# A change to a kernel

A Trainium2 kernel in Tile. Each change is traced through the code before it is run; then its result is given, and at the end why.

## The inputs

From the reference program:

~~~python
D_MODEL = 1024
BATCH = 1
SEQ = 256
DEPTH = 2
MLA_HEADS = 8
MLA_NOPE_DIM = 64
MLA_ROPE_DIM = 32
MLA_V_DIM = 64
MLA_Q_LORA = 256
MLA_KV_LORA = 128
ROPE_THETA = 10000.0
FOX_HEADS = 8
FOX_HEAD_DIM = 64
Q_BLOCK = 128
D_FF = 3584
N_EXPERTS = 8
TOP_K = 2
RMS_EPS = 1e-6
MLA_WIDTH = MLA_HEADS * MLA_V_DIM
FOX_WIDTH = FOX_HEADS * FOX_HEAD_DIM
MLA_QK_DIM = MLA_NOPE_DIM + MLA_ROPE_DIM
IN_WIDTHS = (MLA_Q_LORA, MLA_KV_LORA, MLA_ROPE_DIM, FOX_WIDTH, FOX_WIDTH, FOX_WIDTH, FOX_HEADS, D_MODEL, D_MODEL)
IN_COLS = sum(IN_WIDTHS)
N_DENSE = (DEPTH + 1) // 2
N_MOE = DEPTH // 2
kernel_name = "hybrid_mla_fox_gated_moe_adaln"
_drawn_inputs = setup_inputs
def setup_inputs(seed: int = 0) -> dict:
    key = jax.random.key(seed)
    ks = iter(jax.random.split(key, 40))
    def nrm(shape, scale):
        return jax.random.normal(next(ks), shape, jnp.float32) * scale
    def gain(shape):
        return 1.0 + nrm(shape, 0.02)
    x = nrm((BATCH, SEQ, D_MODEL), 1.0)
    c = nrm((BATCH, D_MODEL), 1.0)
    offsets = jax.random.randint(next(ks), (BATCH, 1), 0, 2048, dtype=jnp.int32)
    positions = offsets + jnp.arange(SEQ, dtype=jnp.int32)[None, :]
    return {
        "x": x,
        "c": c,
        "positions": positions,
        "ada_w": nrm((DEPTH, 2, D_MODEL, 3 * D_MODEL), 0.5 * D_MODEL ** -0.5),
        "ada_b": nrm((DEPTH, 2, 3 * D_MODEL), 0.02),
        "norm_mix_g": gain((DEPTH, D_MODEL)),
        "norm_ffn_g": gain((DEPTH, D_MODEL)),
        "w_in": nrm((DEPTH, D_MODEL, IN_COLS), D_MODEL ** -0.5),
        "b_forget": jax.random.uniform(next(ks), (DEPTH, FOX_HEADS), jnp.float32, 1.0, 4.0),
        "q_norm_g": gain((DEPTH, MLA_Q_LORA)),
        "w_uq": nrm((DEPTH, MLA_Q_LORA, MLA_HEADS * MLA_QK_DIM), MLA_Q_LORA ** -0.5),
        "kv_norm_g": gain((DEPTH, MLA_KV_LORA)),
        "w_ukv": nrm((DEPTH, MLA_KV_LORA, MLA_HEADS * (MLA_NOPE_DIM + MLA_V_DIM)), MLA_KV_LORA ** -0.5),
        "w_branch_mla": nrm((DEPTH, MLA_WIDTH, D_MODEL), MLA_WIDTH ** -0.5),
        "w_branch_fox": nrm((DEPTH, FOX_WIDTH, D_MODEL), FOX_WIDTH ** -0.5),
        "w_out": nrm((DEPTH, D_MODEL, D_MODEL), D_MODEL ** -0.5),
        "dense_w_gate": nrm((N_DENSE, D_MODEL, D_FF), D_MODEL ** -0.5),
        "dense_w_up": nrm((N_DENSE, D_MODEL, D_FF), D_MODEL ** -0.5),
        "dense_w_down": nrm((N_DENSE, D_FF, D_MODEL), D_FF ** -0.5),
        "moe_w_router": nrm((N_MOE, D_MODEL, N_EXPERTS), D_MODEL ** -0.5),
        "moe_w_gate": nrm((N_MOE, N_EXPERTS, D_MODEL, D_FF), D_MODEL ** -0.5),
        "moe_w_up": nrm((N_MOE, N_EXPERTS, D_MODEL, D_FF), D_MODEL ** -0.5),
        "moe_w_down": nrm((N_MOE, N_EXPERTS, D_FF, D_MODEL), D_FF ** -0.5),
        "final_norm_g": gain((D_MODEL,)),
    }
def setup_inputs(seed=0):
    import zlib
    import numpy as np
    out = dict(_drawn_inputs(seed))
    spreads = {}
    factors = {'norm_mix_g': 8.0,
     'norm_ffn_g': 3.563,
     'q_norm_g': 8.0,
     'kv_norm_g': 8.0,
     'final_norm_g': 2.908}
    for name, (base, spread) in spreads.items():
        noise = np.random.default_rng([zlib.crc32(name.encode()), seed]).standard_normal(out[name].shape)
        drawn = base * np.exp(spread * noise) if base else spread * noise
        out[name] = __import__('jax').numpy.asarray(drawn.astype(out[name].dtype))
    for name, factor in factors.items():
        out[name] = (out[name] * factor).astype(out[name].dtype)
    return out
~~~

## The kernel

This version passes the check below. Parts that the changes do not touch are left out, as marked.

~~~python
from contextlib import ExitStack, contextmanager
import concourse.bass as bass
import concourse.tile as tile
from concourse import mybir
from concourse._compat import with_exitstack
F32 = mybir.dt.float32
F32R = mybir.dt.float32r
BF16 = mybir.dt.bfloat16
I32 = mybir.dt.int32
AF = mybir.ActivationFunctionType
OP = mybir.AluOpType
AX = mybir.AxisListType
P = 128
D = 1024
KT = D // P
S = 256
NT = S // P
# ... lines 18 to 21 left out
NE = 8
# ... lines 23 to 36 left out
FA = 1
PLACES = [["c", 0, 1, 2, 4, 6], [8, 10]]
GK0 = 4
WD = 20
WB = 8
WC = 0
# ... lines 43 to 48 stand in the diff
        self.zero = zero
class Work:
    def __init__(self, fn):
        self.fn = fn
@with_exitstack
def trunk(
# ... lines 55 to 59 left out
    moe_w_router, moe_w_gate, moe_w_up, moe_w_down, final_norm_g,
    out,
):
    nc = tc.nc
    PSUM = bass.MemoryType.PSUM
    cst = ctx.enter_context(tc.tile_pool(name="cst", bufs=1))
    wp = ctx.enter_context(tc.tile_pool(name="wp", bufs=1))
    sm = ctx.enter_context(tc.tile_pool(name="sm", bufs=2))
    ps = ctx.enter_context(tc.tile_pool(name="ps", bufs=1, space=PSUM))
    dr = ctx.enter_context(tc.tile_pool(name="dr", bufs=1, space=bass.MemoryType.DRAM))
    def pA():
        return ps.tile([P, 512], F32, tag="A", name="pA", bufs=4)
    def pB():
        return ps.tile([P, 512], F32, tag="B", name="pB", bufs=4)
    mm = nc.tensor.matmul
    act = nc.scalar.activation
    stt = nc.vector.scalar_tensor_tensor
    tt = nc.vector.tensor_tensor
    ts = nc.vector.tensor_scalar
    ENG = mybir.EngineType
    NOSYNC = mybir.DependencyInfo(mybir.DependencyClass.NoSync, mybir.DependencyReason.DATA)
    @contextmanager
    def in_order(*engines):
        had = {i.name for i in nc.cur_bb.bb.instructions}
        yield
        last = {}
        for i in nc.cur_bb.bb.instructions:
            if i.name in had or i.engine not in engines:
                continue
            if i.engine in last:
                tc.add_manual_dep(i, last[i.engine].name, NOSYNC, reason="in_order")
            last[i.engine] = i
    def bcast_rows(ap, n):
        return bass.AP(tensor=ap.tensor, offset=ap.offset, ap=[[0, P]] + [list(d) for d in ap.ap][-n:])
    class Stream:
        def __init__(self):
            self.chunks = []
            self.items = []
            self.nd = 0
            self.ni = 0
            self.out = []
            self.popped = 0
            self.deferred = []
            self.slots = [(wp, "raw", RAW_BUFS)] * RAW_BUFS
# ... lines 104 to 112 stand in the diff
            if self.nd >= len(self.chunks):
                return
            ch = self.chunks[self.nd]
            self.nd += 1
            ch["once"] = once is not None
            pool, tag, bufs = once or self.slots[self.turn % len(self.slots)]
            self.turn += once is None
            t = pool.tile([P, 2048], F32, tag=tag, name="raw", bufs=bufs)
            ch["tile"] = t
            for dst, src in ch["loads"]:
                nc.sync.dma_start(dst(t), src)
        def prime(self):
            for n in range(RAW_BUFS):
                self.dma()
                if n == 0:
                    nc.sync.dma_start(posi, bcast_rows(positions[0], 1))
                if n == 1:
                    nc.sync.dma_start(prm2[0:4, :], q_norm_g.rearrange("l (b p) -> (l b) p", p=P))
                    nc.sync.dma_start(prm2[4:6, :], kv_norm_g)
# ... lines 132 to 141 stand in the diff
                    order.enter_context(tc.issue_after(ins))
                rest = self.step_()
            if after is not None:
                return rest
            with ExitStack() as order:
                for ins in self.gates:
                    order.enter_context(tc.issue_after(ins))
                rest()
        def step_(self):
            ch, it, last = self.items[self.ni]
            self.ni += 1
            raw = ch["tile"]
            if isinstance(it, Work):
                it.fn(raw)
            else:
                hi = wp.tile([P, 2048], F32R, tag="hi", name="hi", bufs=HL_BUFS)
                lo = wp.tile([P, 2048], F32R, tag="lo", name="lo", bufs=HL_BUFS)
# ... lines 159 to 164 left out
            def rest():
# ... lines 166 to 171 left out
        def run_deferred(self, force=False):
            rest = []
# ... lines 174 to 191 left out
        def pop(self):
            self.run_deferred()
            self.popped += 1
            while len(self.out) < self.popped + HL_BUFS - 1 and self.ni < len(self.items):
                self.step()
            return self.out[self.popped - 1]
    W = Stream()
    full = lambda n=2048: (lambda t: t[:, :n])
    grid = lambda n, k=KT, a=0, b=None: (
        lambda t: t[:, :k * n].rearrange("p (k f) -> p k f", f=n)[:, :, a:n if b is None else b])
    rows = lambda w: w.rearrange("(k p) f -> p k f", p=P)
    def chunk_ws(w, a, n=256):
        W.chunk([(grid(n, w.shape[0] // P), rows(w[:, a:a + n]))], [Unit([(full(w.shape[0] // P * n),) * 2])])
    def chunk_wm(w, a):
        for h in range(2):
            W.chunk([(grid(512, 4), rows(w[512 * h:512 * h + 512, a:a + 512]))], [Unit([(full(),) * 2])])
# ... lines 208 to 213 stand in the diff
        raw_f = lambda t: t[:, KT * 160:KT * 168].rearrange("p (k f) -> p k f", f=8)
        dst = lambda a, b: grid(256, KT, a, b)
        parts = [(dst(0, 128), raw_a(0, 128)), (dst(128, 136), raw_f),
                 (dst(160, 176), raw_a(144, 160)), (dst(176, 192), raw_a(128, 144)),
                 (dst(192, 224), raw_a(128, 160)), (dst(224, 256), raw_a(128, 160))]
        W.chunk([(raw_a(0, 160), rows(w_in[l][:, 256:416])), (raw_f, rows(w_in[l][:, 1952:1960]))],
                [Unit(parts, zero=dst(136, 160))])
    def chunk_lora(l):
        raw_q = lambda a, b: (lambda t: t[:, :1536].rearrange("p (k h f) -> p k h f", k=2, h=H)[:, :, :, a:b])
        dst = lambda a, b: (lambda t: t[:].rearrange("p (k h f) -> p k h f", k=2, h=H)[:, :, :, a:b])
        W.chunk([(grid(768, 2), rows(w_uq[l]))],
                [Unit([(dst(0, 96), raw_q(0, 96)), (dst(96, 112), raw_q(80, 96)), (dst(112, 128), raw_q(64, 80))])])
        W.chunk([(full(1024), w_ukv[l])],
                [Unit([(lambda t, b=b: t[:, b * 512:b * 512 + 512].rearrange("p (h f) -> p h f", f=HD),
                        grid(P, H, b * HD, b * HD + HD)) for b in range(2)])])
    def chunk_ada(l, i, j, fn):
# ... lines 230 to 232 left out
    xp = ctx.enter_context(tc.tile_pool(name="xp", bufs=1))
    pre_cm = tc.tile_pool(name="pre", bufs=1, reuse_waits="tile")
# ... lines 235 to 238 left out
    prm = pre.tile([P, P], F32, tag="junk", name="prm", bufs=2)
    prm2 = pre.tile([P, P], F32, tag="junk", name="prm2", bufs=2)[0:6]
# ... lines 241 to 252 left out
    ident = cst.tile([P, P], F32, name="ident")
    ts(ident, jp, 0.0, None, op0=OP.is_equal)
# ... lines 255 to 274 left out
    gate_b = {}
    accs = {}
    def ada_acc(raw, h):
        w3 = grid(512, 4)(raw)
        if h == 0:
            accs[0] = sm.tile([P, 512], F32, tag="acc", name="acc")
        a = accs[0]
        for k in range(4):
            s_ = sc[:, 4 * h + k:4 * h + k + 1]
# ... lines 284 to 288 left out
    def ada_sum(p, a, start=True):
        for b in range(4):
            mm(p[:, b:b + 1], a[:, b * P:b * P + P], ones[:, 0:1], start=start and b == 0, stop=b == 3,
               skip_group_check=True)
# ... lines 293 to 304 left out
    def ada_first(l, i, j):
        def fn(raw, h):
            if h == 0:
                ada_acc(raw, h)
                return
            p = pA()
            w3 = grid(512, 4)(raw)
            for k in range(4):
                mm(p, sc[:, 4 + k:5 + k].to_broadcast([P, P]), w3[:, k, :], start=(k == 0), stop=False)
            mm(p, ones, accs[0], start=False, stop=True)
            cols = sm.tile([P, 4], F32, tag="cols", name="cols")
            for b in range(4):
                junk = pre.tile([P, P], F32, tag="junk", name="junk", bufs=2)
                stt(junk, p[:, b * P:b * P + P], 1.0, ident, op0=OP.mult, op1=OP.mult, accum_out=cols[:, b:b + 1])
            ada_take(l, i, j, cols)
        return fn
    def ada_fn(l, i, j):
        def fn(raw, h):
            a = ada_acc(raw, h)
            if h == 1:
                W.defer(2, lambda: ada_cols(l, i, j, a))
        return fn
    def ada_bcast_fn(l, i, j):
        def fn(raw, h):
            a = ada_acc(raw, h)
            def take(p):
                o = (j - 4) * 512
                tt(gate_b["g"][:, o:o + 512], p, gate_b["b"][:, o:o + 512], op=OP.add)
            if h == 1:
                W.hold(a, take, lambda p, a_: mm(p, ones, a_, start=True, stop=True))
# ... lines 335 to 337 left out
    for l in range(DEPTH):
        early = [(l, 0, 4), (l, 0, 5)]
        rest = [(l, 1, j) for j in (2, 3, 0, 1)]
# ... lines 341 to 369 left out
        if l == 0:
# ... lines 371 to 373 left out
            for i in range(14):
                chunk_ws(dense_w_gate[0], i * 256)
                chunk_ws(dense_w_up[0], i * 256)
                if extra and i >= FA:
                    e = extra.pop(0)
                    chunk_ada(*e, ada_fn(*e) if len(extra) > 1 else ada_bcast_fn(*e))
                if (i >= 2 and i % 2 == 0) or i == 13:
# ... lines 381 to 393 stand in the diff
    nc.vector.memset(sgn, 1.0)
    nc.vector.memset(sgn[64:80], -1.0)
    nc.vector.memset(sgn[96:112], -1.0)
    pt = pB()
    mm(pt[:, 0:2], invr[:].rearrange("o a b -> o (a b)"), ones[0:1, 0:2], start=True, stop=True)
    invc = pre.tile([P, 1], F32, name="invc")
    nc.vector.tensor_copy(invc, pt[:, 0:1])
    def rope_tables(pool):
        ang = pool.tile([P, S], F32, tag="yh0", name="ang")
        kk = pool.tile([P, S], F32, tag="yl0", name="kk")
        nc.vector.tensor_copy(kk, posi)
        ts(ang, kk, invc, None, op0=OP.mult)
        ts(kk, ang, 1.0 / TWO_PI, None, op0=OP.mult)
        ts(kk, kk, MAGIC, None, op0=OP.add)
        ts(kk, kk, -MAGIC, None, op0=OP.add)
        for cc in (C1, C2, C3):
            stt(ang, kk, -cc, ang, op0=OP.mult, op1=OP.add)
        ts(ang, ang, 3.1415925, -3.1415925, op0=OP.min, op1=OP.max)
        act(kk, ang, AF.Sin, scale=0.5)
        act(trig[:, 2, :], ang, AF.Sin)
        tt(kk, kk, kk, op=OP.mult)
# ... lines 415 to 427 left out
    sqr = wp.tile([P, 2048], F32R, tag="hi", name="hi", bufs=HL_BUFS)
# ... lines 429 to 432 left out
    hl_cm = tc.tile_pool(name="hl", bufs=1, reuse_waits="tile")
    hl = hl_cm.__enter__()
    class Sums:
# ... lines 436 to 439 left out
        def add(self, k):
            sq = sm.tile([P, S], F32, tag="sq", name="sq", bufs=3)
# ... lines 442 to 464 left out
    def norm_of(sums, between=None, cols=True, first=None):
        if first is None:
# ... lines 467 to 471 left out
            first = p[:, 0:4:2]
# ... lines 473 to 506 left out
        y = sm.tile([P, 512], F32, tag="acc", name="rmy")
# ... lines 508 to 516 left out
        _, r = norm_of(pss, W.late_pe) if isinstance(pss, Sums) else pss
# ... lines 518 to 535 left out
        mm(o, wh, xh, start=start, stop=False, **kw)
        mm(o, wh, xl, start=False, stop=False, **kw)
        mm(o, wl, xh, start=False, stop=stop, **kw)
    def wm3(o, wh, wl, xh, xl, start, stop):
        mm(o, xh, wh, start=start, stop=False)
        mm(o, xh, wl, start=False, stop=False)
        mm(o, xl, wh, start=False, stop=stop)
    def unit_ws(o, u, xh, xl, kts=KT, n=256, m0=0):
# ... lines 544 to 560 left out
    def mixer(l, pss, router=None):
        with tc.tile_pool(name=f"me{l}", bufs=1, reuse_waits="tile") as me, \
                tc.tile_pool(name=f"mx{l}", bufs=1, reuse_waits="tile") as mx, \
                tc.tile_pool(name=f"mw{l}", bufs=2, reuse_waits="tile") as mw:
# ... lines 565 to 656 left out
            yh = {b: mx.tile([P, 4, S], F32R, tag=f"yh{b}", name="yh") for b in range(2)}
            yl = {b: mx.tile([P, 4, S], F32R, tag=f"yl{b}", name="yl") for b in range(2)}
# ... lines 659 to 766 left out
            pss = Sums((6, 7))
# ... lines 768 to 778 left out
    def dense(pss):
        with tc.tile_pool(name="ff", bufs=2, reuse_waits="tile") as fp:
            hh, hL = modulate(0, 1, pss)
            yp = [pB() for _ in range(4)]
            def down(prev, u, first, last):
                ah, al = prev
                h3 = u[0][:].rearrange("p (a f) -> p a f", f=D)
                l3 = u[1][:].rearrange("p (a f) -> p a f", f=D)
                for a in range(2):
                    for m in range(KT):
                        o = yp[m // 2][:, (m % 2) * S:(m % 2) * S + S]
                        f = slice(m * P, m * P + P)
                        ws3(o, h3[:, a, f], l3[:, a, f], ah[:, a, :], al[:, a, :],
                            first and a == 0 and m % 2 == 0, last and a == 1 and m % 2 == 1, skip_group_check=True)
            q = []
            nd = 0
            for i in range(14):
                if i == 0:
                    pg, pu = two_ws(hh, hL)
                else:
                    pg, pu = pA(), pA()
                    unit_ws(pg, W.pop(), hh, hL)
                sl = fp.tile([P, 512], F32, tag="sl", name="sl")
# ... lines 802 to 805 left out
                ah = fp.tile([P, 2, S], F32R, tag="ah", name="ah", bufs=4)
                al = fp.tile([P, 2, S], F32R, tag="al", name="al", bufs=4)
# ... lines 808 to 816 left out
            for m in range(KT):
                stt(xT[:, m, :], yp[m // 2][:, (m % 2) * S:(m % 2) * S + S], mod[0][1][:, 16 + m:17 + m], xT[:, m, :],
                    op0=OP.mult, op1=OP.add)
                pss2.add(m)
            return pss2
    def moe(l, pss):
        with tc.tile_pool(name="rx", bufs=1, reuse_waits="tile") as rx, \
                tc.tile_pool(name="mo", bufs=1, reuse_waits="tile") as mo, \
                tc.tile_pool(name="mv", bufs=2, reuse_waits="tile") as mv, ExitStack() as late:
            once = tc.tile_pool(name="once", bufs=1, reuse_waits="tile")
            W.widen(rx, RAWX_BUFS, once.__enter__())
            mt = None
            h1 = mo.tile([P, NT, D], F32R, tag="h1", name="h1")
            h2 = mo.tile([P, NT, D], F32R, tag="h2", name="h2")
            XG = {}
            OHM = {}
            def onehot(e):
                oh = mv.tile([P, NT, 2 * P], F32R, tag="oh", name="oh")
                for t in range(NT):
# ... lines 836 to 856 stand in the diff
                    for hp in (h1, h2):
# ... lines 858 to 876 stand in the diff
            def split2(t, g):
# ... lines 878 to 884 stand in the diff
                nc.scalar.copy(lgs[0:8], pl[0:8, 0:S])
                for t in range(NT):
                    for g in range(2):
                        p = pA()
                        for k in range(4):
# ... lines 890 to 896 stand in the diff
            with in_order(ENG.PE, ENG.Activation, ENG.DVE):
                rc, pm = norm_of(pss, between, cols=False)
                for t in range(NT):
                    stt(L[:, t, :], pt[:, 8 * t:8 * t + 8], rc[:, t:t + 1], tb, op0=OP.mult, op1=OP.add)
                order = [(t, g) for g in range(2) for t in range(NT)]
                for o in order:
                    split1(*o)
                x2 = xp.tile([P, NT, D], F32, tag="xT", name="x2")
                def keep(t, g):
                    nc.scalar.copy(x2[:, t, g * 512:g * 512 + 512], xp_[t, g])
                finish, weigh = routing(mo, L, pm)
                split2(0, 0)
                keep(0, 0)
                finish()
# ... lines 911 to 923 stand in the diff
                a = e % 2
# ... lines 925 to 1025 stand in the diff
                act(junk[0], x2[:, 0, h[0]], AF.Square, accum_out=fs[:, 0, 0:1])
                for t, g in ((1, 0), (1, 1), (0, 1)):
                    stt(junk[1], x2[:, t, h[g]], 1.0, x2[:, t, h[g]], op0=OP.mult, op1=OP.mult,
                        accum_out=fs[:, t, g:g + 1])
                tt(fs[:, :, 2], fs[:, :, 0], fs[:, :, 1], op=OP.add)
                act(fs[:, :, 2], fs[:, :, 2], AF.Sqrt, bias=epsc, scale=1.0 / D)
                tt(x2[:, 1, h[0]], x2[:, 1, h[0]], gfin[:, h[0]], op=OP.mult)
                nc.vector.reciprocal(fs[:, :, 3], fs[:, :, 2])
                stt(x2[:, 0, h[0]], x2[:, 0, h[0]], fs[:, 0, 3:4], gfin[:, h[0]], op0=OP.mult, op1=OP.mult)
                nc.sync.dma_start(out[0, 0:P, h[0]], x2[:, 0, h[0]])
                act(x2[:, 1, h[0]], x2[:, 1, h[0]], AF.Copy, scale=fs[:, 1, 3:4])
                nc.scalar.dma_start(out[0, P:2 * P, h[0]], x2[:, 1, h[0]])
                for t in range(NT):
                    stt(x2[:, t, h[1]], x2[:, t, h[1]], fs[:, t, 3:4], gfin[:, h[1]], op0=OP.mult, op1=OP.mult)
                    nc.sync.dma_start(out[0, t * P:t * P + P, h[1]], x2[:, t, h[1]])
# ... lines 1041 to 1046 stand in the diff
    nc.gpsimd.iota(before, pattern=[[0, NT], [-1, NE], [1, NE]], base=0, channel_multiplier=0,
                   allow_small_or_imprecise_dtypes=True)
    ts(before, before, 0.0, 1.0, op0=OP.is_ge, op1=OP.add)
    idr = cst.tile([P, P], F32R, name="idr")
    nc.scalar.activation(idr, ident, AF.Copy)
    tri = cst.tile([P, P], BF16, name="tri")
    ts(tri, jp, 0.0, None, op0=OP.is_gt)
    onb = cst.tile([P, P], BF16, name="onb")
    nc.vector.memset(onb, 1.0)
    wr = cst.tile([P, KT, NE], F32, name="wr")
    tb = cst.tile([P, NE], F32, name="tb")
    gate_b["g"] = cst.tile([P, D], F32, name="gateb")
    gate_b["b"] = gate_b["g"]
    def routing(mo, L, p):
        tag = lambda n, w=NE, dt=F32: mo.tile([P, NT, w], dt, tag=n, name=n)
        four = lambda n: sm.tile([P, NT, NE, NE], F32, tag="sq", name=n, bufs=3)
# ... lines 1063 to 1065 left out
        tt(gt, lo_, le_, op=OP.is_gt)
        tt(ge, lo_, le_, op=OP.is_ge)
        tt(gt, gt, ge, op=OP.add)
        tt(gt, gt, before, op=OP.is_ge)
        n = tag("rn")
        nc.vector.tensor_reduce(n, gt, axis=AX.X, op=OP.add)
        msk = tag("msk", NE, BF16)
        ts(msk, n, 2.0, None, op0=OP.is_lt)
        mm(p[:, 0:8], tri, msk[:, 0, :], start=True, stop=True)
        mm(p[:, 8:16], onb, msk[:, 0, :], start=True, stop=False)
        mm(p[:, 8:16], tri, msk[:, 1, :], start=False, stop=True)
        mm(p[:, 16:24], onb, msk[:, 0, :], start=True, stop=False)
        mm(p[:, 16:24], onb, msk[:, 1, :], start=False, stop=True)
        a = tag("rd")
        most = mo.tile([P, 16], F32, tag="most", name="most")[:, 0:1]
        ts(a, msk, -1000.0, 1000.0, op0=OP.mult, op1=OP.add)
# ... lines 1082 to 1087 stand in the diff
            nc.vector.tensor_reduce(m[:, :, 0:1], L, axis=AX.X, op=OP.max)
            tt(comb, L, bc(0), op=OP.subtract)
            act(comb, comb, AF.Exp)
            tt(comb, comb, msk, op=OP.mult)
            nc.vector.tensor_reduce(m[:, :, 1:2], comb, axis=AX.X, op=OP.add)
            nc.vector.reciprocal(m[:, :, 1:2], m[:, :, 1:2])
# ... lines 1094 to 1102 stand in the diff
                wd = moe_w_down[0][bass.ds(i, 1)].rearrange("o f d -> (o f) d")
# ... lines 1104 to 1121 stand in the diff
                        k = 2 * g + a
                        n = 0
                        for t in range(NT):
                            for hp in (h1, h2):
                                mm(p[:, a * S:a * S + P], hp[:, t, k * P:k * P + P], oh[:, t, 0:P],
# ... lines 1127 to 1138 stand in the diff
                    for w in (wg, wu):
                        p = pA()
                        for half in range(2):
# ... lines 1142 to 1149 stand in the diff
                    tt(sl, sl, gu[1], op=OP.mult)
# ... lines 1151 to 1160 stand in the diff
                        for k in range(2):
# ... lines 1162 to 1170 stand in the diff
                    nc.vector.tensor_copy(tab[:, :, 0:NE - 1], mvd[:, :, 0:NE - 1])
    pss = norm_of(None, first=xsum)
    for n in range(10):
        W.step()
        if n == 3:
            warm(WD)
        if n == 0:
            pt = pA()
            nc.tensor.transpose(pt[:, 0:128], prm, ident)
            nc.scalar.copy(prmc, pt[:, 0:128])
    pt = pA()
    nc.tensor.transpose(pt[:, 128:134], prm2, ident[:6, :6])
    nc.scalar.copy(prmc2, pt[:, 128:134])
    pss = mixer(0, pss)
    with tc.issue_after(W.gates[0]):
# ... lines 1186 to 1188 left out
    pss = dense(pss)
# ... lines 1190 to 1200 left out
    pss = mixer(1, pss, router)
# ... lines 1202 to 1208 left out
def kernel(**inputs):
# ... lines 1210 to 1216 left out
    for name in _INS:
        a = _np.ascontiguousarray(inputs[name])
        arrays[f"in_{name}_dram"] = a
        args.append(nc.dram_tensor(f"in_{name}_dram", a.shape, _mybir.dt.from_np(a.dtype), kind="ExternalInput").ap())
    for i, (shape, dtype) in enumerate(_OUTS):
        dt = _mybir.dt.from_np(_np.dtype(dtype))
        args.append(nc.dram_tensor(f"out_{i}_dram", shape, dt, kind="ExternalOutput").ap())
# ... lines 1224 to 1228 left out
~~~

## The check

Each version is built for the chip and then run in the instruction-level simulator with its race detector on. The run must end, and the outputs must be finite and agree with the reference within bounds. A version can fail by a data race, a semaphore race, a deadlock, NaN or inf, wrong values, a read of memory that it has not written, or a refusal by the build. The simulator fills memory that was never written with NaN and refuses most reads of bytes that still belong to an earlier tile. Tile gives a tile its slot at its first write; tiles of one tag take their slots in the order in which the code first writes them, while other ready work may be reordered; a deadlock over slots is found when the kernel is built.

## Change 1, to the kernel above

~~~diff
--- before.py
+++ after.py
@@ -43,6 +43,8 @@
 MD = (2, 5)
 LT = 3
 HL_BUFS = 3
+BLOCKS = [(0, 256, 4), (512, 512, 2), (1536, 512, 2), (2560, 512, 2)]
+S0, SG = 64, 32
 class Unit:
     def __init__(self, parts, zero=None):
         self.parts = parts
@@ -104,9 +106,13 @@
             self.turn = 0
             self.held = []
             self.gates = []
+            self.raws = []
+            self.nr = 0
         def chunk(self, loads, items):
             ch = {"loads": loads, "tile": None}
             self.chunks.append(ch)
+            if not items:
+                self.raws.append(ch)
             for k, it in enumerate(items):
                 self.items.append((ch, it, k == len(items) - 1))
         def dma(self, once=None):
@@ -132,10 +138,18 @@
         def widen(self, pool, n, once):
             self.dma((once, "once", 1))
             k = self.turn % len(self.slots)
-            self.slots = [(pool, "rawx", n)] * n + self.slots[k:] + self.slots[:k]
+            more = [(pool, "rawx", n)] * n + [(wp, t, HL_BUFS) for t in ("hi", "lo") for _ in range(HL_BUFS)]
+            self.slots = more + self.slots[k:] + self.slots[:k]
             self.turn = 0
-            for _ in range(n):
+            for _ in more:
                 self.dma()
+        def raw(self):
+            self.nr += 1
+            return self.raws[self.nr - 1]["tile"]
+        def refill(self, n):
+            for ch in self.raws[self.nr - n:self.nr]:
+                if not ch["once"]:
+                    self.dma()
         def step(self, after=None):
             with ExitStack() as order:
                 for ins in self.gates if after is None else after:
@@ -208,6 +222,13 @@
     def chunk_rows(w, r):
         for h in range(2):
             W.chunk([(grid(D, 2), rows(w[r + 256 * h:r + 256 * h + 256, :]))], [Unit([(full(),) * 2])])
+    def chunk_block(e, a, w, k):
+        for r in range(0, D, k * P):
+            for m in (moe_w_gate, moe_w_up):
+                W.chunk([(grid(2 * w, k), rows(m[0, e][r:r + k * P, a:a + 2 * w]))], [])
+    def chunk_down(e, a, w, k):
+        for r in range(a, a + 2 * w, 2 * P):
+            W.chunk([(grid(D, 2), rows(moe_w_down[0, e][r:r + 2 * P, :]))], [])
     def chunk_in_a(l):
         chunk_ws(w_in[l], 0)
         raw_a = lambda a, b: grid(160, KT, a, b)
@@ -381,13 +402,12 @@
                     chunk_rows(dense_w_down[0], (i - 2) // 2 * 512 if i < 13 else 6 * 512)
     last = None
     for e in range(NE):
-        for j in range(7):
-            chunk_wm(moe_w_gate[0, e], j * 512)
-            chunk_wm(moe_w_up[0, e], j * 512)
+        for blk in BLOCKS:
+            chunk_block(e, *blk)
             if last is not None:
-                chunk_rows(moe_w_down[0, last[0]], last[1] * 512)
-            last = (e, j)
-    chunk_rows(moe_w_down[0, last[0]], last[1] * 512)
+                chunk_down(*last)
+            last = (e, *blk)
+    chunk_down(*last)
     W.prime()
     trig = pre.tile([P, 3, S], F32, name="trig")
     sgn = pre.tile([P, 16], F32, name="sgn")[:, 0:1]
@@ -836,21 +856,16 @@
                     for a in range(2):
                         ts(oh[:, t, a * P:a * P + P], slot, rank[:, t, e + a:e + a + 1], None, op0=OP.is_equal)
                 OHM[e] = oh
-            def modulated(p, xh, xl, k, n):
-                v = sm.tile([P, S], F32, tag="sq", name="gv", bufs=3)
+            def modulated(p, xg, k, n):
                 g_, s_ = gsc[l][1][:, k:k + 1], mod[l][1][:, k:k + 1]
                 if k in MD:
-                    ts(v[:, 0:n], p, g_, s_, op0=OP.mult, op1=OP.add)
+                    ts(xg[:, k, 0:n], p, g_, s_, op0=OP.mult, op1=OP.add)
                 else:
-                    act(v[:, 0:n], p, AF.Identity, scale=g_, bias=s_)
-                i1 = act(xh[:, k, 0:n], v[:, 0:n], AF.Copy)
-                i2 = tt(xl[:, k, 0:n], v[:, 0:n], xh[:, k, 0:n], op=OP.subtract)
-                return [i1.ins, i2.ins]
+                    act(xg[:, k, 0:n], p, AF.Identity, scale=g_, bias=s_)
             def gather(e, ks=range(KT)):
                 oh = OHM[e]
                 if e not in XG:
-                    XG[e] = [mv.tile([P, KT, 2 * P], F32R, tag=n, name=n, bufs=1) for n in ("xh", "xl")]
-                xh, xl = XG[e]
+                    XG[e] = mv.tile([P, KT, 2 * P], F32, tag="xg", name="xg", bufs=1)
                 for k in ks:
                     p = pB()
                     n = 0
@@ -858,19 +873,98 @@
                         for t in range(NT):
                             mm(p[:, 0:S], hp[:, t, k * P:k * P + P], oh[:, t, :], start=(n == 0), stop=(n == 3))
                             n += 1
-                    ins = modulated(p[:, 0:S], xh, xl, k, S)
-                return ins
-            def proj(p, e, ahead=()):
-                xh, xl = XG[e - e % 2]
-                o = (e % 2) * P
-                for half in range(2):
-                    u = W.pop()
-                    for k in range(4):
-                        kk2 = 4 * half + k
-                        wm3(p, u[0][:, k * 512:k * 512 + 512], u[1][:, k * 512:k * 512 + 512],
-                            xh[:, kk2, o:o + P], xl[:, kk2, o:o + P], kk2 == 0, kk2 == KT - 1)
-                        if kk2 < len(ahead):
-                            W.gates = ahead[kk2]()
+                    modulated(p[:, 0:S], XG[e], k, S)
+            def more(cs, e, fn):
+                with tc.If(cs[e] > S0):
+                    fn(0)
+                    with tc.If(cs[e] > S0 + SG):
+                        fn(1)
+            def unit(st, ahead=()):
+                e, w, nk, (G, U) = st["e"], st["w"], st["nk"], st["p"][:2]
+                xg, o = XG[e - e % 2], (e % 2) * P
+                st["raw"] = [W.raw() for _ in range(2)]
+                for kk in range(nk):
+                    k = st["k"] + kk
+                    for raw, bank in zip(st["raw"], (G, U)):
+                        for c in range(2):
+                            w0 = (2 * kk + c) * w
+                            mm(bank[64 * c:64 * c + 64, 0:w], xg[:, k, o:o + S0], raw[:, w0:w0 + w],
+                               start=k == 0, stop=k == KT - 1)
+                    if kk < len(ahead):
+                        ahead[kk]()
+            def unit_more(st):
+                e, w, nk = st["e"], st["w"], st["nk"]
+                xg, o = XG[e - e % 2], (e % 2) * P + S0
+                if st["k"] == 0:
+                    st["p"] += [pA() for _ in range(2)]
+                def fn(g):
+                    H_ = st["p"][2 + g]
+                    for kk in range(nk):
+                        k = st["k"] + kk
+                        for m, raw in enumerate(st["raw"]):
+                            for c in range(2):
+                                w0 = (2 * kk + c) * w
+                                q = 64 * (m ^ g) + 32 * c
+                                mm(H_[q:q + 32, 0:w], xg[:, k, o + SG * g:o + SG * g + SG], raw[:, w0:w0 + w],
+                                   start=k == 0, stop=k == KT - 1)
+                more(cPE, e, fn)
+                W.refill(2)
+                st["k"] += nk
+            def block(e, blk):
+                return {"e": e, "w": blk[1], "nk": blk[2], "k": 0, "p": [pA() for _ in range(2)]}
+            def proj(st):
+                while st["k"] < KT:
+                    unit(st)
+                    unit_more(st)
+            def gated_units(st):
+                e, w, p = st["e"], st["w"], st["p"]
+                sl = sm.tile([P, 512], F32, tag="acc", name="sl")
+                act(sl[:, 0:w], p[0][:, 0:w], AF.Silu)
+                tt(sl[:, 0:w], sl[:, 0:w], p[1][:, 0:w], op=OP.mult)
+                st["sl"] = sl
+                def fn(g):
+                    a, b = slice(64 * g, 64 * g + 64), slice(64 - 64 * g, 128 - 64 * g)
+                    s_ = sm.tile([P, 512], F32, tag="acc", name="sm")
+                    act(s_[b, 0:w], p[2 + g][a, 0:w], AF.Silu)
+                    tt(am[a, 0:w], s_[b, 0:w], p[2 + g][b, 0:w], op=OP.mult)
+                more(cAD, e, fn)
+            def trans(st):
+                e, n = st["e"], st["w"] // P
+                p = pB()
+                for k in range(n):
+                    nc.tensor.transpose(p[:, k * P:k * P + P], st["sl"][:, k * P:k * P + P], ident)
+                at = mt.tile([P, 4, P], F32, tag="at", name="at")
+                nc.scalar.copy(at[:, 0:n, :], p[:, 0:n * P].rearrange("p (a s) -> p a s", s=P))
+                p = pB()
+                with tc.If(cPE[e] > S0):
+                    for k in range(n):
+                        nc.tensor.transpose(p[:, k * P:k * P + P], am[:, k * P:k * P + P], ident)
+                with tc.If(cAD[e] > S0):
+                    nc.scalar.copy(atm[:, 0:n, :], p[:, 0:n * P].rearrange("p (a s) -> p a s", s=P))
+                st["at"] = at
+            Y = {}
+            def down(st, first, last):
+                e, n, at = st["e"], st["w"] // P, st["at"]
+                if first:
+                    Y[e] = [pB() for _ in range(2)]
+                y, ym = Y[e]
+                for h in range(n):
+                    raw = W.raw()
+                    fs = [(i, *divmod(2 * h + i, n)) for i in range(2)]
+                    for i, c, f in fs:
+                        a, z = first and h == i == 0, last and h == n - 1 and i == 1
+                        for d in range(2):
+                            mm(y[64 * d:64 * d + 64, :], at[:, f, 64 * c:64 * c + 64],
+                               raw[:, i * D + 512 * d:i * D + 512 * d + 512], start=a, stop=z)
+                    def fn(g):
+                        for i, c, f in fs:
+                            a, z = first and h == i == g == 0, last and h == n - 1 and i == 1
+                            for d in range(4):
+                                mm(ym[32 * d:32 * d + 32, S * g:S * g + S],
+                                   atm[:, f, 64 * g + 32 * c:64 * g + 32 * c + 32],
+                                   raw[:, i * D + S * d:i * D + S * d + S], start=a, stop=z, skip_group_check=True)
+                    more(cPE, e, fn)
+                    W.refill(1)
             xp_ = {}
             def split1(t, g):
                 act(h1[:, t, g * 512:g * 512 + 512], xp_[t, g], AF.Copy, scale=rc[:, t:t + 1])
@@ -878,7 +972,6 @@
                 o = slice(g * 512, g * 512 + 512)
                 stt(h2[:, t, o], xp_[t, g], rc[:, t:t + 1], h1[:, t, o], op0=OP.mult, op1=OP.subtract)
             def between():
-                rest.append(W.step([pss.sq_ins]))
                 for k in (6, 7):
                     router(k)
                 lgs = sm.tile([P, S], F32, tag="u", name="lgs", bufs=2)
@@ -890,7 +983,6 @@
                             nc.tensor.transpose(p[:, k * P:k * P + P], xT[:, 4 * g + k, t * P:t * P + P], ident)
                         xp_[t, g] = p
                     nc.tensor.transpose(pt[:, 8 * t:8 * t + 8], lgs[0:8, t * P:t * P + P], ident[:8, :8])
-            rest = []
             pl = rl[0]
             pt = pl[:, S:S + 24]
             L = mo.tile([P, NT, NE], F32, tag="L", name="L")
@@ -911,13 +1003,22 @@
                 onehot(0)
                 for o in order[1:]:
                     split2(*o)
+                keep(*order[1])
                 gather(0, range(4))
-                ahead = [lambda k=k: gather(0, (k,)) for k in range(4, KT)]
-                ahead[LT] = (lambda f: lambda: (rest.pop()(), f())[1])(ahead[LT])
-                first = pA()
-                proj(first, 0, ahead)
-                for o in order[1:]:
+                st = block(0, BLOCKS[0])
+                unit(st, [lambda k=k: gather(0, (k,)) for k in range(4, KT)])
+                for o in order[2:]:
                     keep(*o)
+            cPE = [nc.values_load(cnt[0:1, e:e + 1], engines=[ENG.PE], min_val=0, max_val=S) for e in range(NE)]
+            cAD = [nc.values_load(cnt[0:1, e:e + 1], engines=[ENG.Activation, ENG.DVE], min_val=0, max_val=S)
+                   for e in range(NE)]
+            am = mv.tile([P, 512], F32, tag="am", name="am", bufs=1)
+            nc.gpsimd.memset(am, 0.0)
+            yv = mv.tile([P, D], F32, tag="yv", name="yv", bufs=1)
+            nc.gpsimd.memset(yv[S0:P, :], 0.0)
+            atm = mv.tile([P, 4, P], F32, tag="atm", name="atm", bufs=1)
+            unit_more(st)
+            proj(st)
             OHT = {}
             def onehot_t(e):
                 oh = OHM[e - e % 2]
@@ -925,101 +1026,59 @@
                 p = pB()
                 for t in range(NT):
                     mm(p[:, t * P:t * P + P], oh[:, t, a * P:a * P + P], idr, start=True, stop=True)
-                o = mt.tile([P, S], F32R, tag="oht", name="oht")
-                act(o, p[:, 0:S], AF.Copy)
+                o = mt.tile([P, S], F32, tag="oht", name="oht")
+                nc.scalar.copy(o, p[:, 0:S])
                 OHT[e] = o
-            def gated(y, g):
-                f = slice(g * 512, g * 512 + 512)
-                yh = mt.tile([P, 512], F32R, tag="yh", name="yh", bufs=1)
-                yl = mt.tile([P, 512], F32R, tag="yl", name="yl", bufs=1)
-                v = sm.tile([P, 512], F32, tag="acc", name="yg")
-                tt(v, y, gate_b["g"][:, f], op=OP.mult)
-                act(yh, v, AF.Copy)
-                tt(yl, v, yh, op=OP.subtract)
-                return yh, yl
-            def scatter(e, o, y, whole=False):
+            def scatter(e, o, v):
                 for g in range(2):
-                    if whole:
-                        f = slice(g * 512, g * 512 + 512)
-                        v = sm.tile([P, 512], F32, tag="acc", name="yg")
-                        tt(v, y[g], gate_b["g"][:, f], op=OP.mult)
-                        for t in range(NT):
-                            p = pB()
-                            mm(p, o[:, t * P:t * P + P].bitcast(F32), v, start=True, stop=True)
-                            stt(x2[:, t, f], p, comb[:, t, e:e + 1], x2[:, t, f], op0=OP.mult, op1=OP.add)
-                        continue
-                    yh, yl = gated(y[g], g)
+                    f = slice(g * 512, g * 512 + 512)
                     for t in range(NT):
-                        f = slice(g * 512, g * 512 + 512)
                         p = pB()
-                        mm(p, o[:, t * P:t * P + P], yh, start=True, stop=False)
-                        mm(p, o[:, t * P:t * P + P], yl, start=False, stop=True)
+                        mm(p, o[:, t * P:t * P + P], v[:, f], start=True, stop=True)
                         stt(x2[:, t, f], p, comb[:, t, e:e + 1], x2[:, t, f], op0=OP.mult, op1=OP.add)
-            Y = {}
-            def trans(a, tags=("ath", "atl")):
-                p = pB()
-                for k in range(4):
-                    nc.tensor.transpose(p[:, k * P:k * P + P], a[:, k * P:k * P + P], ident)
-                ah, al = [mv.tile([P, KT, 2 * P], F32R, tag=n, name=n, bufs=1)[:, 0:4, 0:P] if n[0] == "x" else
-                          mt.tile([P, 4, P], F32R, tag=n, name=n, bufs=1) for n in tags]
-                act(ah, p, AF.Copy)
-                tt(al, p[:].rearrange("p (a s) -> p a s", a=4), ah, op=OP.subtract)
-                return ah, al
-            def down(e, j, at):
-                ah, al = at
-                if j == 0:
-                    Y[e] = [pB() for _ in range(2)]
-                for half in range(2):
-                    u = W.pop()
-                    kg = [(k, g) for k in range(2) for g in range(2)]
-                    if (e, j, half) == (NE - 1, 6, 1):
-                        kg = [(k, g) for g in range(2) for k in range(2)]
-                    for k, g in kg:
-                        f = 2 * half + k
-                        w0 = k * D + g * 512
-                        wm3(Y[e][g], u[0][:, w0:w0 + 512], u[1][:, w0:w0 + 512], ah[:, f, :], al[:, f, :],
-                            j == 0 and f == 0, j == 6 and f == 3)
+            def rows_of(e):
+                y, ym = Y.pop(e)
+                for d in range(2):
+                    a, f = slice(64 * d, 64 * d + 64), slice(512 * d, 512 * d + 512)
+                    tt(yv[0:S0, f], y[a, :], gate_b["g"][a, f], op=OP.mult)
+                def fn(g):
+                    for d in range(4):
+                        a, f = slice(32 * d, 32 * d + 32), slice(S * d, S * d + S)
+                        tt(yv[S0 + SG * g:S0 + SG * g + SG, f], ym[a, S * g:S * g + S], gate_b["g"][a, f], op=OP.mult)
+                more(cAD, e, fn)
+                return yv
             prev = None
             for e in range(NE):
-                for j in range(7):
-                    pg = first if (e, j) == (0, 0) else pA()
-                    if (e, j) != (0, 0):
-                        proj(pg, e)
-                    at = None
-                    if prev is not None and mt is None:
-                        once.__exit__(None, None, None)
-                        mt = late.enter_context(tc.tile_pool(name="mt", bufs=2, reuse_waits="tile"))
+                for i, blk in enumerate(BLOCKS):
+                    if (e, i) != (0, 0):
+                        st = block(e, blk)
+                        proj(st)
+                    gated_units(st)
+                    if (e, i) == (0, 1):
+                        weigh()
+                    if i == len(BLOCKS) - 1 and e % 2 == 1 and e + 1 < NE:
+                        onehot(e + 1)
+                        gather(e + 1)
                     if prev is not None:
-                        at = trans(prev[2])
-                    sl = sm.tile([P, 512], F32, tag="acc", name="sl")
-                    act(sl, pg, AF.Silu)
-                    pu = pA()
-                    proj(pu, e)
-                    tt(sl, sl, pu, op=OP.mult)
-                    if e == 0 and j == 1:
-                        with tc.issue_after(W.gates[0]), tc.issue_after(W.gates[1]):
-                            weigh()
-                    if j == 6 and e % 2 == 1 and e + 1 < NE:
-                        with tc.issue_after(W.gates[1]):
-                            onehot(e + 1)
-                        gather(e + 1)
-                    if (e, j) == (NE - 1, 6):
-                        end = trans(sl, ("xh", "xl"))
-                    if prev is not None:
-                        down(prev[0], prev[1], at)
-                    prev = (e, j, sl)
-                    if j == 0 and e > 0:
+                        if mt is None:
+                            once.__exit__(None, None, None)
+                            mt = late.enter_context(tc.tile_pool(name="mt", bufs=2, reuse_waits="tile"))
+                            trans(prev)
+                        down(prev, i == 1, i == 0)
+                    if (e, i) != (0, 0):
+                        trans(st)
+                    prev = st
+                    if i == 0 and e > 0:
                         onehot_t(e - 1)
-                    if j == 0 and e > 0:
-                        scatter(e - 1, OHT.pop(e - 1), Y.pop(e - 1))
+                        scatter(e - 1, OHT.pop(e - 1), rows_of(e - 1))
             onehot_t(NE - 1)
             gfin = rx.tile([P, 2048], F32, tag="rawx", name="gfin", bufs=RAWX_BUFS)[:, 0:D]
             nc.scalar.dma_start(gfin, bcast_rows(final_norm_g, 1))
-            down(prev[0], prev[1], end)
-            scatter(NE - 1, OHT.pop(NE - 1), Y.pop(NE - 1), True)
-            overflow(mo, mv, mt, h1, h2, modulated, scatter)
+            down(prev, False, True)
+            scatter(NE - 1, OHT.pop(NE - 1), rows_of(NE - 1))
+            overflow(mo, mv, mt, h1, h2, modulated, scatter, yv)
             fs = mo.tile([P, NT, 4], F32, tag="fs", name="fs")
-            junk = [mt.tile([P, 512], F32, tag=n, name=n, bufs=1) for n in ("yh", "yl")]
+            junk = [mt.tile([P, 512], F32, tag=n, name=n, bufs=1) for n in ("ja", "jb")]
             h = [slice(g * 512, g * 512 + 512) for g in range(2)]
             with in_order(ENG.DVE, ENG.Activation):
                 act(fs[:, 0, 3:4], x2[:, 0, 0:1], AF.Sqrt, scale=0.0, bias=ones[:, 0:1])
@@ -1041,6 +1100,7 @@
     rank = cst.tile([P, NT, NE], F32, name="rank")
     comb = cst.tile([P, NT, NE], F32, name="comb")
     ovf = cst.tile([1, 1], I32, name="ovf")
+    cnt = cst.tile([1, NE], I32, name="cnt")
     slot = cst.tile([P, P], F32, name="slot")
     nc.gpsimd.iota(slot, pattern=[[1, P]], base=0, channel_multiplier=0, allow_small_or_imprecise_dtypes=True)
     before = cst.tile([P, NT, NE, NE], F32, name="before")
@@ -1082,6 +1142,7 @@
         def finish():
             tt(rank, a, p[:, 0:16].rearrange("p (t e) -> p t e", t=NT), op=OP.add)
             nc.vector.tensor_reduce(most, p[:, 16:24], axis=AX.X, op=OP.max)
+            nc.vector.tensor_copy(cnt, p[0:1, 16:24])
         def weigh():
             m = tag("rm", 2)
             bc = lambda i: m[:, :, i:i + 1].to_broadcast([P, NT, NE])
@@ -1094,9 +1155,9 @@
             tt(comb, comb, bc(1), op=OP.mult)
             nc.vector.tensor_copy(ovf, most[0:1])
         return finish, weigh
-    def overflow(mo, mv, mt, h1, h2, modulated, scatter):
-        cnt = nc.values_load(ovf[0:1, 0:1], min_val=0, max_val=S)
-        with tc.If(cnt > P):
+    def overflow(mo, mv, mt, h1, h2, modulated, scatter, yv):
+        most = nc.values_load(ovf[0:1, 0:1], min_val=0, max_val=S)
+        with tc.If(most > P):
             with tc.For_i(0, NE, 1) as i:
                 wg = moe_w_gate[0][bass.ds(i, 1)].rearrange("o d f -> (o d) f")
                 wu = moe_w_up[0][bass.ds(i, 1)].rearrange("o d f -> (o d) f")
@@ -1104,18 +1165,13 @@
                 def weights(src, k):
                     t = wp.tile([P, 2048], F32, tag="raw", name="raw", bufs=RAW_BUFS)
                     nc.sync.dma_start(t[:].rearrange("p (k f) -> p k f", k=k), rows(src))
-                    hi = wp.tile([P, 2048], F32R, tag="hi", name="hi", bufs=HL_BUFS)
-                    lo = wp.tile([P, 2048], F32R, tag="lo", name="lo", bufs=HL_BUFS)
-                    act(hi, t, AF.Copy)
-                    tt(lo, t, hi, op=OP.subtract)
-                    return hi, lo
+                    return t
                 oh = mv.tile([P, NT, 2 * P], F32R, tag="oh", name="oh")
                 rk = mo.tile([P, NT], F32, tag="rk", name="rk")
                 ts(rk, rank[:, :, 0], float(P), None, op0=OP.subtract)
                 for t in range(NT):
                     ts(oh[:, t, 0:P], slot, rk[:, t:t + 1], None, op0=OP.is_equal)
-                xh = mv.tile([P, KT, 2 * P], F32R, tag="xh", name="xh", bufs=1)
-                xl = mv.tile([P, KT, 2 * P], F32R, tag="xl", name="xl", bufs=1)
+                xg = mv.tile([P, KT, 2 * P], F32, tag="xg", name="xg", bufs=1)
                 for g in range(4):
                     p = pB()
                     for a in range(2):
@@ -1127,12 +1183,12 @@
                                    start=(n == 0), stop=(n == 3))
                                 n += 1
                     for a in range(2):
-                        modulated(p[:, a * S:a * S + P], xh, xl, 2 * g + a, P)
+                        modulated(p[:, a * S:a * S + P], xg, 2 * g + a, P)
                 p = pB()
                 for t in range(NT):
                     mm(p[:, t * P:t * P + P], oh[:, t, 0:P], idr, start=True, stop=True)
-                oht = mt.tile([P, S], F32R, tag="oht", name="oht")
-                act(oht, p[:, 0:S], AF.Copy)
+                oht = mt.tile([P, S], F32, tag="oht", name="oht")
+                nc.scalar.copy(oht, p[:, 0:S])
                 y = [pB() for _ in range(2)]
                 for j in range(7):
                     gu = []
@@ -1142,8 +1198,7 @@
                             u = weights(w[512 * half:512 * half + 512, j * 512:j * 512 + 512], 4)
                             for k in range(4):
                                 kk2 = 4 * half + k
-                                wm3(p, u[0][:, k * 512:k * 512 + 512], u[1][:, k * 512:k * 512 + 512],
-                                    xh[:, kk2, 0:P], xl[:, kk2, 0:P], kk2 == 0, kk2 == KT - 1)
+                                mm(p, xg[:, kk2, 0:P], u[:, k * 512:k * 512 + 512], start=kk2 == 0, stop=kk2 == KT - 1)
                         gu.append(p)
                     sl = sm.tile([P, 512], F32, tag="acc", name="sl")
                     act(sl, gu[0], AF.Silu)
@@ -1151,10 +1206,8 @@
                     p = pB()
                     for k in range(4):
                         nc.tensor.transpose(p[:, k * P:k * P + P], sl[:, k * P:k * P + P], ident)
-                    ah = mt.tile([P, 4, P], F32R, tag="ath", name="ath", bufs=1)
-                    al = mt.tile([P, 4, P], F32R, tag="atl", name="atl", bufs=1)
-                    act(ah, p, AF.Copy)
-                    tt(al, p[:].rearrange("p (a s) -> p a s", a=4), ah, op=OP.subtract)
+                    at = mt.tile([P, 4, P], F32, tag="at", name="at")
+                    nc.scalar.copy(at, p[:].rearrange("p (a s) -> p a s", s=P))
                     for half in range(2):
                         r0 = j * 512 + 256 * half
                         u = weights(wd[r0:r0 + 256, :], 2)
@@ -1162,9 +1215,11 @@
                             f = 2 * half + k
                             for g in range(2):
                                 w0 = k * D + g * 512
-                                wm3(y[g], u[0][:, w0:w0 + 512], u[1][:, w0:w0 + 512], ah[:, f, :], al[:, f, :],
-                                    j == 0 and f == 0, j == 6 and f == 3)
-                scatter(0, oht, y)
+                                mm(y[g], at[:, f, :], u[:, w0:w0 + 512], start=j == 0 and f == 0, stop=j == 6 and f == 3)
+                for g in range(2):
+                    f = slice(g * 512, g * 512 + 512)
+                    tt(yv[:, f], y[g], gate_b["g"][:, f], op=OP.mult)
+                scatter(0, oht, yv)
                 for tab in (rank, comb):
                     mvd = mo.tile([P, NT, NE], F32, tag="mvd", name="mvd")
                     nc.vector.tensor_copy(mvd[:, :, 0:NE - 1], tab[:, :, 1:NE])
~~~

### Trace

1. Hunks in order.
- Constants: `BLOCKS`, `S0, SG = 64, 32`.
- `Stream`: item-less chunks are listed in `raws`. `widen` adds the three `hi` and three `lo` slots as raw slots. `raw` and `refill` are new.
- `chunk_block` and `chunk_down` replace the MoE weight chunks.
- `modulated` and `gather`: one F32 tile `xg` in place of `xh` and `xl`.
- New: `unit`, `unit_more`, `gated_units`, `rows_of`; rewritten: `trans`, `down`. They touch tags A and B, `acc`, `at`, the raw slots, and the single tiles `xg`, `am`, `atm`, `yv`, among others.
- `between` loses one `W.step`; `keep` calls move.
- The expert loop has four blocks per expert. `cnt` is new, and `overflow` works in F32.

2. Do the weight chunks tile the matrices? Block (0,256,4) covers columns 0-511 with 4 row tiles, 4·512 = 2048 elements. Each (a,512,2) covers 1024 columns with 2 row tiles, also 2048. The ends are 512, 1536, 2560 and 3584. `w0 = (2 * kk + c) * w` reads row tile kk, half c; its last trip starts at 1536 in both forms. Consumption is gate/up pairs, and the previous block's down chunks follow the current block's pairs, as in the loop. This agrees.

3. Do slots turn consistently? After `widen`, `turn` is n+6, so the next load takes the oldest `raw` slot, which holds the first chunk consumed. The `once` chunk is skipped by `if not ch["once"]`, so one load follows each freed slot. `once.__exit__` comes after 4+8 = 12 chunks are consumed; `RAW_BUFS`, which places the `once` chunk, is left out. The `hi`/`lo` slots hold F32 after the last Unit is popped.

4. PSUM halves. `bank[64 * c:64 * c + 64, 0:w]` starts at partitions 0 and 64; `H_[q:q + 32]` starts at 0, 32, 64, 96. Each is a column tile with its own quadrants, so a `start` on one half leaves the other's bits alone. For `ym`, g=0 and g=1 share quadrants at columns 0 and 256. Only g=0's first matmul has `start`. The Trainium skill's PSUM page says this clears bits over the whole bank for those quadrants, so g=1's first matmul overwrites. Legal idiom.

5. Down indices. `divmod(2 * h + i, n)`: n=2 gives (0,0),(0,1),(1,0),(1,1); n=4 ends at (1,3). Row tile 2h+i is half c, tile f, matching `at[:, f, 64c:]`. `first` is true at i=1 (previous block 0), `last` at i=0 (previous block 3); the final call is `down(prev, False, True)`. One Y pair is live at a time: `rows_of(e-1)` pops it in iteration (e,0), before (e,1) makes the next.

6. New operands. In `gated_units`, g=0 has gate on rows 0-63 and up on 64-127; `s_[b]` and `p[2 + g][b]` start together. g=1 swaps both through `m ^ g`. One PSUM input each. `yv[0:S0]` reads `y` and `gate_b` from the same start partition. No GpSimd access to PSUM: the memsets are on SBUF tiles.

7. Are unwritten bytes read? `am` is zeroed whole; `yv` has rows 64-127 zeroed and rows 0-63 written each expert. `atm` is not zeroed, but it is written under `cAD[e] > S0` and read under `cPE[e] > S0`, the same count, with all 128 columns copied. Stale `yv` rows meet zero one-hot rows. `cnt` is written in `finish` before both `values_load` lists.

8. Tag A at the start: four `xp_` tiles are live. `keep(0, 0)` and `keep(*order[1])` with the split2 calls free two, which G and U take. `unit_more` runs after `keep` of the rest, so H0 and H1 find slots.

9. Space. `mv`: minus 16 KiB for `xh`/`xl`, plus 8 for `xg`, 2 `am`, 4 `yv`, 2 `atm`: net zero. `mt`: before 2+4+4 KiB, after 2+4+4 KiB. For these two pools the sums are equal; `cnt` adds one small tile in `cst`.

10. Can `am`, a single tile, be overwritten before its transpose? Steady state, say (3,2): `gated_units(st)` writes `am`, `trans(st)` in the same trip reads it. The first trips differ.
- (0,0): `gated_units(st)` writes `am` for block 0; `prev is None`, and `if (e, i) != (0, 0): trans(st)` skips the transpose. `prev = st`.
- (0,1): `proj(st)`, then `gated_units(st)`, whose `tt(am[a, 0:w], ...)` with w=512 overwrites columns 0-511.
- Only then `trans(prev)` runs for block 0, reading `am[:, k * P:k * P + P]`, k=0,1.

The main values survive because each block has its own `st["sl"]`; `am` has no such copy. Program order is the dependency order kept for these accesses, so block 0's slots 64 and up receive block 1's activations, columns 0-255.

11. What reaches the output? `trans(prev)` puts those values in `atm`, and `down(prev, True, False)` multiplies them with `w_down` rows 0-511 into `ym` of expert 0. They go through `yv[64:128]` and `scatter` into `x2`. They are finite and wrong for every token of expert 0 with rank 64 to 127. The condition is `cnt[0] > 64`; the mean is 256·2/8 = 64, so it depends on the drawn routing. At 64 or fewer the branches are skipped and nothing differs.

12. Tag `acc`, two slots. In (0,1) `sl` of block 0 and `sl` of block 1 are both live when `s_` wants a slot inside the If. The first is freed by the transposes in `trans(prev)`, later in code. Those PE transposes need only that `sl`, `ident` and a B bank, none depending on the If, so they can be placed earlier as ready work. Whether the builder does so around a conditional is not shown; a build deadlock stays possible.

13. Remaining places. The overflow path uses `xg`, `at` and `yv` with full 128-row writes and matching halves. The removed `W.step([pss.sq_ins])` stepped a MoE Unit, and none exists now. `ahead` has four entries for nk=4, so k 4-7 are gathered before `unit_more` returns to them.

14. Weighing. The printed lines show block 0's extra rows of expert 0 taken from the wrong block whenever that expert has more than 64 tokens, a near-even event per draw. The slot wait on `acc` is a lesser risk through the build. The forecast is finite wrong values, with a pass if expert 0 stays within 64.

Verdict before the run: it gives wrong values (chance of passing: 27 in 100).

### Result

The version deadlocked.

~~~text
DeadlockException: Deadlock detected!
Tile oh_11289 (needed by I-11290, InstTensorScalarPtr from kernel.py::857) is waiting for a slot of tag 'oh' (without tag= or offset=, a tile's tag is its name) of pool 'mv' (bufs=2); all of that tag's slots are held by oh_7423, oh_9333.
Tile sm_7905 (needed by I-7904, BassTileConditionalBlock from kernel.py::878) is waiting for a slot of tag 'acc' of pool 'sm' (bufs=2); only 1 of that tag's slots is held (by sl_7901), but this control-flow block can't start until as many are free as its body uses.
Tile pA_8011 (needed by I-8013, BassTileConditionalBlock from kernel.py::878) is waiting for a slot of tag 'A' of pool 'ps' (bufs=4); all of that tag's slots are held by pA_7789, pA_7790, pA_8001, pA_8002.
Tile raw_7960 (needed by I-7961, InstDMACopy from kernel.py::129) is waiting for a slot of tag 'hi' of pool 'wp' (bufs=3); all of that tag's slots are held by raw_7317, raw_7319, raw_7321.
Tile raw_8033 (needed by I-8034, InstDMACopy from kernel.py::129) is waiting for a slot of tag 'lo' of pool 'wp' (bufs=3); all of that tag's slots are held by raw_7323, raw_7325, raw_7327.
Tile raw_8091 (needed by I-8092, InstDMACopy from kernel.py::129) is waiting for a slot of tag 'raw' (without tag= or offset=, a tile's tag is its name) of pool 'wp' (bufs=4); all of that tag's slots are held by raw_7710, raw_7712, raw_7764, raw_7766.
Tile raw_8158 (needed by I-8159, InstDMACopy from kernel.py::129) is waiting for a slot of tag 'rawx' of pool 'rx' (bufs=7); all of that tag's slots are held by raw_7809, raw_7837, raw_7839, raw_7867, raw_7869, raw_7897, raw_7899.
If the tiles on a line above must be live at the same time, raise bufs= for their tag or give some of them another tag.
  line 1279, in kernel: with _tile.TileContext(nc) as tc:
~~~

## Trying a fix

Eleven loads precede `sl_7901` (raw four, rawx seven): twelve chunks less the `once` chunk, so it is block 1's `sl`, in trip (0,1). The If of `gated_units` creates `s_` in both `fn` calls and needs two free `acc` slots of two. `sl_7901` is freed by `trans(st)`, whose B tile comes after the `am` transposes of `trans(prev)`. Those read `am` after block 1's If writes it: a cycle, joining steps 10 and 12. The `A`, raw and `oh` waits follow. Both lines come from the change. A repair must transpose block 0 before block 1 overwrites `am`, and ask one slot for `s_`. Its two halves are disjoint partitions, so one tile serves without more space. Calling `gated_units` after `trans(prev)` leaves the opening of `mt` in place.

~~~diff
--- before.py
+++ after.py
@@ -923,7 +923,7 @@
                 tt(sl[:, 0:w], sl[:, 0:w], p[1][:, 0:w], op=OP.mult)
                 st["sl"] = sl
+                s_ = sm.tile([P, 512], F32, tag="acc", name="sm")
                 def fn(g):
                     a, b = slice(64 * g, 64 * g + 64), slice(64 - 64 * g, 128 - 64 * g)
-                    s_ = sm.tile([P, 512], F32, tag="acc", name="sm")
                     act(s_[b, 0:w], p[2 + g][a, 0:w], AF.Silu)
                     tt(am[a, 0:w], s_[b, 0:w], p[2 + g][b, 0:w], op=OP.mult)
@@ -1054,5 +1054,4 @@
                         st = block(e, blk)
                         proj(st)
-                    gated_units(st)
                     if (e, i) == (0, 1):
                         weigh()
@@ -1065,4 +1064,6 @@
                             mt = late.enter_context(tc.tile_pool(name="mt", bufs=2, reuse_waits="tile"))
                             trans(prev)
+                    gated_units(st)
+                    if prev is not None:
                         down(prev, i == 1, i == 0)
                     if (e, i) != (0, 0):
~~~

Each block now holds one `sl` and one `s_`, which fit two slots, and block 0's `sl` is read before block 1's If. `am` is transposed before its next write, so step 10's wrong values go too. No space is added. `weigh` and the later `gather` calls now come before `gated_units`, on which neither depends. The remaining risk is a second deadlock among tags A and B around the conditional blocks, or a numerical or race fault that the build error hid. Chance of passing: 60 in 100.

The patched version passed the check.

The pass confirms the two edits together, and not on a chip. They cure the fault: the If now asks one `acc` slot, and `am` is read before its next write. By the code, either edit breaks the printed cycle; "must transpose" holds for the values alone, and no run tested one edit without the other. `weigh` and later `gather` calls now precede `gated_units` in code; no part of the change is lost.

## Why change 1 failed

The rule comes from the message, for this block: it can't start until as many `acc` slots are free "as its body uses", so here the tiles of the nested branches add up before the first one is written. Before the change, the expert loop had no conditional: each `sl` or `yg` took its `acc` slot when one was free, and the last reader of `sl`, its transposes, waited for no block that wanted the same tag.

On a chip. The build stops while the instructions are being ordered, so no program exists and nothing reaches a chip.

The trace in hindsight. Step 12 looked at the right tag and the right trip, (0,1), but counted block 0's `sl` as live and only one `s_`. Block 0's transposes were evidently placed earlier, as it allowed; block 1's own `sl` plus `s_` of `fn(0)` plus `s_` of `fn(1)` is three, against two slots, since `fn(1)` is nested in the outer If. Block 0's If has the same count in (0,0), but its `sl` could be read first; block 1's could not, because its transposes wait in tag B behind the `am` transposes, which wait for that If.

Step 8 stopped at the first `unit_more`. Later, H0 and H1 of block 1 plus G and U of block 2 are four `A` tiles, and the next two H tiles depend on the stuck If. Step 2 also misstated an offset: the last `w0` is 1536 only for w=512; for w=256 with four row tiles it is 7·256 = 1792, which still ends at 2048.

Step 14 then ranked a routing-dependent fault above the deadlock, though a build that stops never reaches wrong values. Step 10's reading of `am` holds in the printed lines. The patched version transposes block 0 first, so no run printed here shows whether that overwrite would have failed the check with this draw.

To carry over. When a tile is first written inside a runtime conditional, wherever its `tile()` call stands, while another tile of its tag is live across it, count every tile of its tag in the whole body, nested branches included, add the others live across it, and compare with `bufs`. Then check whether the live one's last reader comes after the conditional in the code, and whether that reader can be placed before it.
